# A change to a kernel

A Trainium2 kernel in raw Bass. Each change is traced through the code before it is run; then its result is given, and at the end why.

## The inputs

From the reference program:

~~~python
D_MODEL = 1024
BATCH = 1
SEQ = 256
DEPTH = 1
DEC_BATCH = 8
DEC_SEQ = 8
PAST_LEN = 2048
PAGE_SIZE = 128
CHUNK = 128
A_GROUPS = 8
A_GROUP_DIM = D_MODEL // 8
A_WIDTH = A_GROUPS * A_GROUP_DIM
POOL_WINDOWS = (2, 4, 8, 16)
POOL_GROUPS = len(POOL_WINDOWS)
POOL_GROUP_DIM = D_MODEL // 8
POOL_WIDTH = POOL_GROUPS * POOL_GROUP_DIM
POOL_HIST = max(POOL_WINDOWS) - 1
MEM_LEN = 256
MEM_HEADS = 4
MEM_HEAD_DIM = D_MODEL // 8
MEM_WIDTH = MEM_HEADS * MEM_HEAD_DIM
N_BRANCHES = 3
OFF_P = 2 * A_WIDTH
OFF_Q = OFF_P + POOL_WIDTH
OFF_G = OFF_Q + MEM_WIDTH
C_IN = OFF_G + N_BRANCHES * D_MODEL
N_EXPERTS = 32
TOP_K = 4
D_FF = D_MODEL
SWIGLU_LIMIT = 7.0
SWIGLU_ALPHA = 1.702
EXPERT_BLOCK = 128
LN_EPS = 1e-5
DN_ALPHA = (2 * DEPTH) ** 0.25
DN_BETA = (8 * DEPTH) ** -0.25
kernel_name = 'gated_hybrid_chunkmlp_pool_memattn_moe'
~~~

The reference program's inputs, by name, type and shape:

~~~text
x_prompt: float32 [1, 256, 1024]
x_sample: float32 [8, 8, 1024]
state_pool: float32 [1, 8, 15, 512]
cache_mem_k: float32 [1, 8, 256, 4, 128]
cache_mem_v: float32 [1, 8, 256, 4, 128]
mem_prompt: float32 [1, 256, 1024]
w_in: float32 [1, 1024, 6144]
b_in: float32 [1, 6144]
ln_v_g: float32 [1, 1024]
ln_v_b: float32 [1, 1024]
w_s: float32 [1, 8, 128, 128]
b_s: float32 [1, 8, 128]
w_a_out: float32 [1, 1024, 1024]
w_pool: float32 [1, 4, 128, 128]
ls_pool: float32 [1, 512]
w_b_out: float32 [1, 512, 1024]
w_mk: float32 [1, 1024, 512]
w_mv: float32 [1, 1024, 512]
w_m_out: float32 [1, 512, 1024]
w_o: float32 [1, 1024, 1024]
ln1_g: float32 [1, 1024]
ln1_b: float32 [1, 1024]
w_r: float32 [1, 1024, 32]
b_r: float32 [1, 32]
w1: float32 [1, 32, 1024, 2048]
b1: float32 [1, 32, 2048]
w2: float32 [1, 32, 1024, 1024]
b2: float32 [1, 32, 1024]
ln2_g: float32 [1, 1024]
ln2_b: float32 [1, 1024]
~~~

## The kernel

This version passes the check below. Parts that the changes do not touch are left out, as marked.

~~~python
from contextlib import ExitStack
import concourse.bass as bass
from concourse import mybir
F32 = mybir.dt.float32
F32R = mybir.dt.float32r
BF16 = mybir.dt.bfloat16
I32 = mybir.dt.int32
ALU = mybir.AluOpType
ACT = mybir.ActivationFunctionType
AX = mybir.AxisListType
# ... lines 11 to 16 stand in the diff
GA = 8
HEADS, MEM = 4, 256
PG, HIST = 4, 15
WINDOWS = [2, 4, 8, 16]
NE, TOPK = 32, 4
CAP = 64
PASSES = T // CAP
SCALE = float(P) ** -0.5
# ... lines 25 to 33 left out
TILE_ORDER = (2, 0, 1)
# ... lines 35 to 76 left out
def build(nc, a, o):
    ctx = ExitStack()
    with ctx:
        def sem(name):
            return ctx.enter_context(nc.semaphore(name))
# ... lines 82 to 87 left out
        def at(name, shape, off, dt=F32):
            return nc.alloc_sbuf_tensor_at(name, shape, dt, offset=off)
# ... lines 90 to 108 left out
        yacc = at("yacc", [P, 3, D], rX)
# ... lines 110 to 121 left out
        rD = region(10240)
# ... lines 123 to 136 left out
        b2x = at("b2x", [3 * NE, D], rE + 8192)
        x_hi = at("x_hi", [P, 3, D], rE, F32R)
        ln2 = at("ln2", [P, 2, D], rE + 12288)
        b2s = at("b2s", [3 * NE, D], rE + 20480, BF16)
        rF = region(10240)
        qT = at("qT", [P, HEADS, T], rF)
# ... lines 143 to 148 stand in the diff
        Pp = at("Pp", [P, HEADS, 2, MEM], rG)
        pout = at("pout", [P, PG * P], rG)
        ln1 = at("ln1", [P, 2, D], rG)
        gm, sg, lin = (at(n, [P, 512], rG + 2048 * i) for i, n in enumerate(("gm", "sg", "lin")))
# ... lines 153 to 161 left out
        act_s = at("act_s", [P, 512], rJ + 4096)
        actT = at("actT", [P, 4, 2, CAP], rJ + 6144)
        pickT = at("pickT", [P, T], rJ + 8192)
# ... lines 165 to 173 left out
        ident = small("ident", [P, P])
# ... lines 175 to 195 left out
        brb = small("brb", [P, NE])
        mx = small("mx", [P, 10])
        nmx = small("nmx", [P, 10])
# ... lines 199 to 204 stand in the diff
        lg = small("lg", [P, 3, NE])
        top8 = small("top8", [P, 3, 8])
        gt = at("gt", [P, 3, NE], rH)
# ... lines 208 to 218 left out
        ps = ctx.enter_context(nc.psum_tensor("ps", [P, 8, 512], F32))
        slot_full = [sem(f"slot_full{i}") for i in range(HR)]
        big_full = [sem(f"big_full{i}") for i in range(BIGS)]
        spare_full = sem("spare_full")
        slot_free = sem("slot_free")
        bank_full = [sem(f"bank_full{i}") for i in range(8)]
        bank_free = [sem(f"bank_free{i}") for i in range(8)]
        x_in = [sem(f"x_in{tt}") for tt in range(3)]
        bias_in, vparam_in, const_in, ws_in, hist_in, ln_in, b1_in, b2_in = (sem(n) for n in (
            "bias_in", "vparam_in", "const_in", "ws_in", "hist_in", "ln_in", "b1_in", "b2_in"))
        cv_out, mkv_out, pout_out, hist_out, y_out = (sem(n) for n in (
            "cv_out", "mkv_out", "pout_out", "hist_out", "y_out"))
        consts, ops_pool, ops_dve = sem("consts"), sem("ops_pool"), sem("ops_dve")
        first_low = sem("first_low")
        w_high, w_low, x_high, mem_high, a_high, a_low, o_high, yb_high, h_high, h_low = (sem(n) for n in (
            "w_high", "w_low", "x_high", "mem_high", "a_high", "a_low", "o_high", "yb_high", "h_high", "h_low"))
        gb1_in, ones_ready, wr_ready, rt_bias = (sem(n) for n in ("gb1_in", "ones_ready", "wr_ready", "rt_bias"))
        v_norm, wsT_ready, a_ready = (sem(n) for n in ("v_norm", "wsT_ready", "a_ready"))
# ... lines 237 to 243 stand in the diff
            "lg_ready", "ge_ready", "mask_ready", "ebias_ready", "npass_ready"))
        slots_moved, pick_ready, sel_ready, pickg_ready, pickT_turned, pickT_ready = (sem(n) for n in (
            "slots_moved", "pick_ready", "sel_ready", "pickg_ready", "pickT_turned", "pickT_ready"))
        x_halved, x_split, rows_done, rows_copied = (sem(n) for n in (
            "x_halved", "x_split", "rows_done", "rows_copied"))
        xg_done, xg_ready, up_done, gm_ready, lin_ready = (sem(n) for n in (
            "xg_done", "xg_ready", "up_done", "gm_ready", "lin_ready"))
        sg_ready, act_ready, act_turned, actT_ready = (sem(n) for n in (
            "sg_ready", "act_ready", "act_turned", "actT_ready"))
        last_done, last_added = sem("last_done"), sem("last_added")
        y_done, y_left_out, y_right_out, part_done, part_added = (sem(n) for n in (
            "y_done", "y_left_out", "y_right_out", "part_done", "part_added"))
# ... lines 256 to 287 left out
        BIAS = {k: v // P for k, v in OFF.items()}
        LS_COL = 48
        def source(kind, i):
# ... lines 291 to 299 left out
            w = {"mk": "w_mk", "mv": "w_mv", "wa": "w_a_out", "wo": "w_o"}[kind]
            return wcols(a[w], 256 * i)
        block = ctx.enter_context(nc.Block())
        def gate_used(n):
# ... lines 304 to 311 stand in the diff
            link(nc.vector.scalar_tensor_tensor(out=v, in0=v, scalar=mv[r, tt, 0:1], in1=g[r, c],
                                                op0=ALU.subtract, op1=ALU.mult))
            return nc.vector.scalar_tensor_tensor(out=v, in0=v, scalar=rstd[r, tt:tt + 1], in1=b[r, c],
                                                  op0=ALU.mult, op1=ALU.add)
        def turned(copy, tt, h):
            m = ROWS[tt]
            copy(x1T[:, 4 * h:4 * h + 4, P * tt:P * tt + m],
                 bank("x1T", tt, h)[:, 0:4 * m].rearrange("p (k t) -> p k t", k=4)).then_inc(*frees("x1T", tt, h))
        @block.sync
        def _(sp):
            slots = list(SLOTS)
            for m in range(2):
                sp.dma_start(x[:, m, :], a["x_prompt"][P * m:P * m + P, :]).then_inc(x_in[m], 16)
            sp.dma_start(x[0:64, 2, :], a["x_sample"]).then_inc(x_in[2], 16)
            for n, key in enumerate(slots):
                if n >= HR:
                    sp.wait_ge(*full(*last_use(*slots[n - HR])))
# ... lines 329 to 331 left out
                if n == 2:
                    for i, row in enumerate((a["ln_v_g"], a["ln_v_b"])):
                        sp.dma_start(bvb[:, i, :], rows(row)).then_inc(vparam_in, 16)
                elif n == HR - 1:
                    sp.dma_start(wsr[:, :, :], a["w_s"].rearrange("g t s -> t g s")).then_inc(ws_in, 16)
                    sp.dma_start(bsb[:, :, :].rearrange("p g t -> p (g t)"),
                                 rows(a["b_s"].rearrange("g t -> (g t)"))).then_inc(const_in, 16)
                    sp.dma_start(wpool[:, :, :], a["w_pool"].rearrange("g c d -> c g d")).then_inc(const_in, 16)
                    sp.dma_start(wr[:, :, :].rearrange("p (j k) e -> p j k e", k=2),
                                 a["w_r"].rearrange("(j p k) e -> p j k e", p=P, k=2)).then_inc(const_in, 16)
                    sp.dma_start(brb[:, :], rows(a["b_r"])).then_inc(const_in, 16)
            def load(e, par, j):
# ... lines 344 to 349 left out
                dst, full_sem = big[:, n, :], big_full[n]
                if par and j == BIGS - 1:
                    dst, full_sem = spare[:, :], spare_full
                sp.dma_start(dst, src).then_inc(full_sem, 16)
            def last(q, e, par):
                sp.wait_ge(y_done, q * NE + e - 1)
                load(bass.ds(e, 1), par, BIGS - 1)
            def others(q, e, par):
                before = q * NE + e - 1
                for j in range(BIGS - 1):
                    if j == W1_BIGS - 1:
                        sp.wait_ge(up_done, before + 1)
                    else:
                        sp.wait_ge(slot_free, before * FREED + (j if j < W1_BIGS else j - 1) + 1)
                    load(bass.ds(e, 1), par, j)
            sp.wait_ge(*full(*last_use("wm", 1)))
            for j in range(2):
                load(slice(0, 1), 0, j)
            sp.wait_ge(*full(*last_use("wo", 0)))
            load(slice(0, 1), 0, 2)
            sp.wait_ge(ebias_ready, 1)
            load(slice(1, 2), 1, BIGS - 1)
            sp.wait_ge(*full(*last_use("wo", 2)))
            load(slice(0, 1), 0, 3)
            sp.wait_ge(*full(*last_use("wo", 3)))
# ... lines 375 to 386 left out
            sp.wait_ge(npass_ready, 1)
            passes = sp.value_load(npass[0:1, 0:1], min_val=1, max_val=PASSES)
            with sp.If(passes > 1):
                with sp.Fori(1, passes) as q:
                    with sp.Fori(1, PAIRS + 1) as i:
# ... lines 392 to 404 stand in the diff
            def link(ins):
                n[0] += 1
                ins.then_inc(ops_pool, 1)
                pool.wait_ge(ops_pool, n[0])
            def select(out, op, fill, base, pattern, mult):
                return pool.affine_select(out=out, in_=out, compare_op=op, fill=fill, base=base,
                                          pattern=pattern, channel_multiplier=mult)
            link(pool.memset(ident[:, :], 0.0))
            select(ident[:, :], ALU.not_equal, 1.0, 0, [[-1, P]], 1).then_inc(consts, 1)
# ... lines 414 to 436 left out
            def lows(*keys):
                for key in keys:
                    pool.wait_ge(w_high, SPLITS.index(key) + 1)
# ... lines 440 to 445 left out
            pool.tensor_tensor(channels(ring_lo[:, 0, :], 1), channels(ring[:, 0, :], 1),
                               channels(w_hi[:, 0, :], 1).bitcast(F32), ALU.subtract).then_inc(w_low, 1)
# ... lines 448 to 458 left out
            for m in range(2):
                pool.wait_ge(*copied("mv", m))
            pool.dma_start(o["mv"].rearrange("(m p) c -> p m c", m=2), mvp[:, :, :]).then_inc(mkv_out, 16)
# ... lines 462 to 471 left out
            for i, w in enumerate(("ln1_g", "ln1_b")):
                pool.dma_start(gb1[:, i, :].rearrange("p (j k) -> p j k", k=2),
                               a[w].rearrange("(j p k) -> p j k", p=P, k=2)).then_inc(gb1_in, 16)
# ... lines 475 to 480 stand in the diff
            pool.wait_ge(*full("yb", 0))
            for r in range(3):
                pool.dma_start(b1x[r * NE:(r + 1) * NE, :], a["b1"]).then_inc(b1_in, 16)
            lows(*SPLITS[at_b + 2:])
            def right_half(nth, buf, tt, g, b):
                r, c = slice(0, ROWS[tt]), slice(HALF, D)
                pool.wait_ge(right_normal, nth)
                link(pool.tensor_tensor(buf[r, tt, c], buf[r, tt, c], g[r, c], ALU.mult))
                return pool.tensor_tensor(buf[r, tt, c], buf[r, tt, c], b[r, c], ALU.add)
            pool.wait_ge(x_halved, 1)
# ... lines 491 to 498 stand in the diff
            pool.wait_ge(hist_out, 16)
        @block.scalar
        def _(act):
# ... lines 502 to 504 left out
            act.activation(stats[:, 0, 0, :], ident[:, 0:6], ACT.Gelu_apprx_tanh)
            def high(*key):
                i = SPLITS.index(key)
# ... lines 508 to 510 left out
                act.copy(w_hi[:, i % 2, :], slot(*key)).then_inc(w_high, 1)
            def high_after(*key):
                high(*SPLITS[SPLITS.index(key) + 2])
            for k in range(KD):
                act.wait_ge(*full("xT", k))
                act.copy(xT_hi[:, k, :], bank("xT", k)[:, 0:T]).then_inc(x_high, 1)
            act.wait_ge(w_high, 1)
            high("v", 1)
            def root(nth, tt):
                r = slice(0, ROWS[tt])
                act.wait_ge(var_ready, nth)
                act.activation(rstd[r, tt:tt + 1], rstd[r, tt:tt + 1], ACT.Sqrt).then_inc(std_ready, 1)
            def normal_right(nth, buf, tt, done):
                r = slice(0, ROWS[tt])
                act.wait_ge(rstd_ready, nth)
                act.activation(buf[r, tt, HALF:D], buf[r, tt, HALF:D], ACT.Identity, bias=shift[r, tt:tt + 1],
                               scale=rstd[r, tt:tt + 1]).then_inc(done, 1)
            act.wait_ge(*copied("bias", 0))
            for c in range(KD):
                act.wait_ge(*full("v", c))
                act.activation(vT[:, c, :], bank("v", c)[:, 0:T], ACT.Gelu_apprx_tanh,
                               bias=bT[:, BIAS["v"] + c:BIAS["v"] + c + 1]).then_inc(*frees("v", c))
                if c % 2:
                    high_after("v", c // 2)
            for c in range(KD):
                act.wait_ge(*full("u", c))
                act.activation(uT[:, c, :], bank("u", c)[:, 0:T], ACT.Gelu_apprx_tanh,
                               bias=bT[:, BIAS["u"] + c:BIAS["u"] + c + 1]).then_inc(*frees("u", c))
# ... lines 539 to 552 left out
            for g in range(GA):
                act.wait_ge(a_ready, g + 1)
                act.copy(aT_hi[:, g, :], uT[:, g, :]).then_inc(a_high, 1)
# ... lines 556 to 558 left out
            for i in range(2):
                act.wait_ge(*full("mkp", i))
                act.copy(mkp[:, i, :], bank("mkp", i)).then_inc(*frees("mkp", i))
            for h in range(HEADS):
                act.wait_ge(*full("q", h))
                act.activation(qT[:, h, :], bank("q", h)[:, 0:T], ACT.Identity,
                               bias=bT[:, BIAS["q"] + h:BIAS["q"] + h + 1]).then_inc(*frees("q", h))
                if h % 2:
                    high_after("q", h // 2)
            for g in range(PG):
                act.wait_ge(*full("p", g))
                act.activation(pcur[:, g, :], bank("p", g)[:, 0:T], ACT.Identity,
                               bias=bT[:, BIAS["p"] + g:BIAS["p"] + g + 1]).then_inc(*frees("p", g))
            for h in range(HEADS):
                act.wait_ge(sm_max, h + 1)
                for lt in range(2):
                    j = 2 * h + lt
                    ins = act.activation(Pp[:, h, lt, :], bank("sc", h)[:, lt * MEM:(lt + 1) * MEM], ACT.Exp,
                                         bias=nmx[:, j:j + 1], scale=SCALE, accum_out=ssum[:, j:j + 1])
                ins.then_inc(*frees("sc", h))
            for hp in range(2):
# ... lines 580 to 584 left out
                act.activation(Ps[:, hp, :], bank("ss", hp)[:, 0:MEM], ACT.Exp, bias=nmx[:, 8 + hp:9 + hp],
                               scale=SCALE, accum_out=ssum[:, 8 + hp:9 + hp]).then_inc(*frees("ss", hp))
            for kind, h in (("pt", 0), ("pt", 1), ("o", 0), ("pt", 2), ("o", 1), ("pt", 3), ("o", 2), ("o", 3)):
# ... lines 588 to 591 left out
                else:
                    act.copy(oT_hi[:, h, 0:SEQ], bank("o", h)[:, 0:SEQ]).then_inc(o_high, 1)
            act.wait_ge(*full("sv", 0))
            act.copy(sov[:, 0, :], bank("sv", 0)).then_inc(*frees("sv", 0))
            for i in range(2):
                high_after("p", i)
            def gate(kind, c, n):
# ... lines 599 to 601 left out
                act.activation(gbuf[:, n % 4, :], bank(kind, c)[:, 0:T], ACT.Sigmoid,
                               bias=bT[:, BIAS[kind] + c:BIAS[kind] + c + 1]).then_inc(*frees(kind, c))
# ... lines 604 to 608 left out
            for g in range(PG):
                act.wait_ge(*full("yb", g))
                act.activation(ybT_hi[:, g, :], bank("yb", g)[:, 0:T], ACT.Copy,
                               scale=bT[:, LS_COL + g:LS_COL + g + 1]).then_inc(yb_high, 1)
            for gk, wk, first in (("gB", "wb", KD), ("gM", "wm", 2 * KD)):
                for i in range(2):
# ... lines 615 to 618 left out
                    if wk == "wm":
                        for c in range(4 * i, 4 * i + 4):
                            act.wait_ge(h_added, KD + c + 1)
                            act.copy(hT_hi[:, c, :], hT[:, c, :]).then_inc(h_high, 1)
# ... lines 623 to 625 left out
            def halve(tt):
                r = slice(0, ROWS[tt])
                act.wait_ge(x1_left, TILE_ORDER.index(tt) + 1)
                act.wait_ge(x1_right, TILE_ORDER.index(tt) + 1)
                act.copy(x_hi[r, tt, :], x[r, tt, :]).then_inc(x_halved, 1)
# ... lines 631 to 644 left out
            def rows_gathered(g, h):
                act.wait_ge(rows_done, 2 * g + h + 1)
                act.copy(xrow[:, HALF * h:HALF * h + HALF], ps[:, XG + h, :]).then_inc(rows_copied, 1)
            def gathered(g, h):
                act.wait_ge(xg_done, 2 * g + h + 1)
                for k in range(4 * h, 4 * h + 4):
                    ins = act.activation(xg[:, k, :, :].rearrange("p e c -> p (e c)"),
                                         ps[:, XG + h, P * (k % 4):P * (k % 4) + P], ACT.Identity,
                                         bias=gb1[:, 1, k:k + 1], scale=gb1[:, 0, k:k + 1])
                ins.then_inc(xg_ready, 1)
            def pair(q, i):
                for par in range(2):
                    e = (q * NE + 2 * i) + par
# ... lines 658 to 668 stand in the diff
            for h in range(2):
                rows_gathered(0, h)
            for h in range(2):
                gathered(0, h)
            act.wait_ge(lg_ready, 1)
            act.activation(ge[:, :, :], ge[:, :, :], ACT.Exp).then_inc(ge_ready, 1)
            pair(0, 0)
            with act.Fori(1, PAIRS) as i:
                pair(0, i)
            act.wait_ge(npass_ready, 1)
            passes = act.value_load(npass[0:1, 0:1], min_val=1, max_val=PASSES)
            with act.If(passes > 1):
                with act.Fori(1, passes) as q:
                    for h in range(2):
                        rows_gathered(q * (PAIRS + 1), h)
                    for h in range(2):
# ... lines 685 to 695 stand in the diff
            def link(ins):
                n[0] += 1
                ins.then_inc(ops_dve, 1)
                dve.wait_ge(ops_dve, n[0])
            def moments(tt, parts, nth):
                r = slice(0, ROWS[tt])
                link(dve.bn_aggr(mv[r, tt, :], stats[r, tt, 0:parts, :].rearrange("p c s -> p (c s)")))
                dve.tensor_scalar(rstd[r, tt:tt + 1], mv[r, tt, 1:2], EPS, None, ALU.add).then_inc(var_ready, 1)
            def normal_left(tt):
                v = x[0:ROWS[tt], tt, 0:HALF]
                return dve.tensor_scalar(v, v, mv[0:ROWS[tt], tt, 0:1], rstd[0:ROWS[tt], tt:tt + 1],
                                         ALU.subtract, ALU.mult)
            def inverse(tt, nth):
                r = slice(0, ROWS[tt])
                dve.wait_ge(std_ready, nth)
                link(dve.reciprocal(rstd[r, tt:tt + 1], rstd[r, tt:tt + 1]))
                dve.tensor_scalar(shift[r, tt:tt + 1], mv[r, tt, 0:1], rstd[r, tt:tt + 1], -1.0,
                                  ALU.mult, ALU.mult).then_inc(rstd_ready, 1)
# ... lines 714 to 725 left out
            dve.tensor_tensor(channels(ring_lo[:, 0, :], 0), channels(ring[:, 0, :], 0),
                              channels(w_hi[:, 0, :], 0).bitcast(F32), ALU.subtract).then_inc(first_low, 1)
            dve.wait_ge(*full("bias", 0))
            dve.tensor_copy(bT[:, :], bank("bias", 0)[:, 0:52]).then_inc(*frees("bias", 0))
# ... lines 730 to 757 left out
            for nth, tt in enumerate(TILE_ORDER):
                inverse(tt, 1 + nth)
                norm_half(link, vn, tt, 0, bvb[:, 0, :], bvb[:, 1, :])
                norm_half(link, vn, tt, 1, bvb[:, 0, :], bvb[:, 1, :]).then_inc(v_norm, 1)
# ... lines 762 to 765 left out
            for i in range(4):
                dve.wait_ge(mem_high, i + 1)
                two = slice(2 * i, 2 * i + 2)
                dve.tensor_tensor(memT_lo[:, two, :], bank("mem", i).rearrange("p (k m) -> p k m", k=2),
                                  memT_hi[:, two, :].bitcast(F32), ALU.subtract).then_inc(*frees("mem", i))
            dve.wait_ge(*full("bd", 0))
            dve.tensor_tensor(bd[:, :, :], bank("bd", 0)[0:64, :].rearrange("p (g t) -> p g t", g=GA),
                              bdmask[:, :, :].rearrange("p b t -> p (b t)").unsqueeze(1)
                              .broadcast_to([NB * LS, GA, NB * LS]), ALU.mult).then_inc(*frees("bd", 0))
# ... lines 775 to 779 left out
            for g in range(GA):
# ... lines 781 to 793 left out
                dve.tensor_tensor(uT[:, g, :], uT[:, g, :], tmp, ALU.mult).then_inc(a_ready, 1)
# ... lines 795 to 797 left out
            for i in range(2):
                dve.wait_ge(*full("mv", i))
                dve.tensor_copy(mvp[:, :, 256 * i:256 * i + 256], bank("mv", i).rearrange("p (m n) -> p m n", m=2))\
                   .then_inc(*frees("mv", i))
            link(dve.memset(qmask[:, :, :], 0.0))
            def row_max(j, w, scores):
                link(dve.tensor_reduce(mx[:, j:j + w], scores, AX.X, ALU.max))
                dve.tensor_scalar(nmx[:, j:j + w], mx[:, j:j + w], -SCALE, None, ALU.mult).then_inc(sm_max, 1)
# ... lines 806 to 820 left out
            def o_lower(h):
                dve.wait_ge(o_high, h + 1)
                dve.tensor_tensor(oT_lo[:, h, 0:SEQ], bank("o", h)[:, 0:SEQ], oT_hi[:, h, 0:SEQ].bitcast(F32),
                                  ALU.subtract).then_inc(*frees("o", h))
# ... lines 825 to 932 left out
            for g, w in (("gB", "wb"), ("gM", "wm")):
# ... lines 934 to 936 left out
                for c in range(KD):
# ... lines 938 to 942 left out
                    dve.tensor_tensor(hT[:, c, :], hT[:, c, :], gbuf[:, c % 4, :], ALU.add).then_inc(h_added, 1)
# ... lines 944 to 946 left out
            dve.wait_ge(ln_in, 64)
            dve.wait_ge(*full("rb", 0))
            dve.tensor_tensor(brb[:, :], bank("rb", 0)[:, 0:NE], brb[:, :], ALU.add).then_inc(*frees("rb", 0))
            for s, tt in TOKEN_ORDER:
# ... lines 951 to 963 left out
                if s + n_slots == 4:
                    nth = TILE_ORDER.index(tt)
# ... lines 966 to 973 left out
            for tt in TILE_ORDER:
                r = slice(0, ROWS[tt])
                if tt < 2:
                    dve.wait_ge(x_halved, TILE_ORDER.index(tt) + 1)
# ... lines 978 to 980 left out
                dve.tensor_tensor(lg[r, tt, :], bank("rt", tt)[r, 0:NE], brb[r, :], ALU.add).then_inc(*frees("rt", tt))
# ... lines 982 to 995 left out
            dve.tensor_tensor(mask[:, :, :], gt[:, :, :], eq[:, :, :], ALU.add).then_inc(mask_ready, 1)
# ... lines 997 to 1007 left out
            def picks(i):
                two = bass.ds(2 * i, 2)
                dve.tensor_tensor(pick[:, 0:2, :, :],
                                  slotj[:, :].unsqueeze(1).unsqueeze(1).broadcast_to([P, 2, 2, CAP]),
                                  slotv[:, 0:2, two].unsqueeze(3).broadcast_to([P, 2, 2, CAP]), ALU.is_equal)
                dve.tensor_tensor(pick[0:64, 2, :, :], slotj[0:64, :].unsqueeze(1).broadcast_to([64, 2, CAP]),
                                  slotv[0:64, 2, two].unsqueeze(2).broadcast_to([64, 2, CAP]), ALU.is_equal)\
                   .then_inc(pick_ready, 1)
            def choose(e, par):
                dve.tensor_copy(sel[:, par, :], selcol[:, bass.ds(e, 1)].broadcast_to([3 * NE, CAP]))\
                   .then_inc(sel_ready, 1)
            def right_output(e, par):
# ... lines 1020 to 1030 stand in the diff
                picks(i + 1)
                for par in range(2):
                    for tt in range(3):
                        r = slice(0, ROWS[tt])
                        ins = dve.tensor_scalar(pickg[r, tt, par, :], slotj[r, :],
                                                slotv[r, tt, bass.ds(2 * i + par, 1)],
                                                gates[r, tt, bass.ds(2 * i + par, 1)], ALU.is_equal, ALU.mult)
# ... lines 1038 to 1049 stand in the diff
                for par in range(2):
                    e = 2 * n + par
                    dve.wait_ge(up_done, e + 1)
                    dve.tensor_scalar(gm[:, :], ps[:, GB, :], SW_LIMIT, None, ALU.min).then_inc(gm_ready, 1)
                    dve.tensor_scalar(lin[:, :], ps[:, LB, :], -SW_LIMIT, SW_LIMIT, ALU.max, ALU.min)\
                       .then_inc(lin_ready, 1)
                    dve.wait_ge(lin_ready, e + 1)
                    dve.wait_ge(sg_ready, e + 1)
                    dve.scalar_tensor_tensor(out=act_s[:, :], in0=lin[:, :], scalar=1.0, in1=sg[:, :],
                                             op0=ALU.add, op1=ALU.mult).then_inc(act_ready, 1)
# ... lines 1060 to 1067 stand in the diff
                right_output(2 * n + 1, 1)
            dve.wait_ge(pout_out, 32)
            picks(0)
# ... lines 1071 to 1073 left out
            link(dve.tensor_reduce(cmax[:, 1:2], late[:, :], AX.X, ALU.add))
            dve.tensor_scalar(npass[:, :], cmax[:, 1:2], 1.0, None, ALU.add).then_inc(npass_ready, 1)
            dve.wait_ge(npass_ready, 1)
            dve.wait_ge(ge_ready, 1)
            link(dve.tensor_tensor(ge[:, :, :], ge[:, :, :], mask[:, :, :], ALU.mult))
# ... lines 1079 to 1083 left out
            with dve.Fori(1, PAIRS) as i:
                pair(0, i)
            passes = dve.value_load(npass[0:1, 0:1], min_val=1, max_val=PASSES)
            with dve.If(passes > 1):
                with dve.Fori(1, passes) as q:
                    dve.wait_ge(rows_done, q * (2 * PAIRS + 2))
                    dve.tensor_scalar(slotv[:, 0:2, 0:NE], slotv[:, 0:2, 0:NE], -float(CAP), None, ALU.add)
                    dve.tensor_scalar(slotv[0:64, 2, 0:NE], slotv[0:64, 2, 0:NE], -float(CAP), None, ALU.add)\
                       .then_inc(slots_moved, 1)
                    dve.wait_ge(slots_moved, q)
# ... lines 1094 to 1119 stand in the diff
                if TILES[key] >= 8:
                    pe.wait_ge(bank_free[TILES[key] % 8], TILES[key] // 8)
                return bank(*key)
            def contract(out, pairs):
                last = len(pairs) - 1
                for k, (lhsT, rhs) in enumerate(pairs):
                    ins = pe.matmul(out, lhsT, rhs, start=(k == 0), stop=(k == last))
                return ins
            def to_channels(kind, c, rhs, nk=KD):
# ... lines 1129 to 1133 left out
                for step, (w, x_part) in enumerate(((hi, 0), (hi, 1), (lo, 0))):
                    if (kind, c, step) == ("v", 0, 2):
                        pe.wait_ge(first_low, 1)
                    else:
                        pe.wait_ge(w_low if step == 2 else w_high, SPLITS.index(key) + 1)
                    for k in range(nk):
                        if (kind, c) == ("v", 0) and step < 2:
                            pe.wait_ge(*((x_high, k + 1), copied("xT", k))[step])
# ... lines 1142 to 1144 left out
            def to_tokens(kind, srcT, high, low):
# ... lines 1146 to 1149 left out
                for s, tt in TOKEN_ORDER:
# ... lines 1151 to 1153 left out
                    for j, sj in enumerate(ss):
# ... lines 1155 to 1158 left out
                        for n, (step, k) in enumerate(order):
                            if k == 0:
                                pe.wait_ge(w_high if step < 2 else w_low, SPLITS.index((kind, sj)) + 1)
                            if (s, tt) == (0, 0):
                                pe.wait_ge((high, low, high)[step], k + 1)
# ... lines 1164 to 1177 left out
            pe.transpose(opens("bias", 0)[:, 0:52], brow[:, :], ident[0:52, 0:52]).then_inc(*fills("bias", 0))
# ... lines 1179 to 1212 left out
            for i in range(2):
                w, out = parts("mk", i), opens("mk", i)
                for hh in range(2):
                    for step, (wp, mp) in enumerate(((0, 0), (0, 1), (1, 0))):
                        pe.wait_ge(w_low if wp else w_high, SPLITS.index(("mk", i)) + 1)
# ... lines 1218 to 1229 left out
            for i in range(2):
                w, out = parts("mv", i), opens("mv", i)
                for m in range(2):
                    for step, (wp, mp) in enumerate(((0, 0), (0, 1), (1, 0))):
                        pe.wait_ge(w_low if wp else w_high, SPLITS.index(("mv", i)) + 1)
# ... lines 1235 to 1237 left out
                ins.then_inc(*fills("mv", i))
# ... lines 1239 to 1279 left out
            for kind, h in (("pt", 0), ("pt", 1), ("o", 0), ("pt", 2), ("o", 1), ("pt", 3), ("o", 2), ("o", 3)):
# ... lines 1281 to 1288 left out
                else:
                    pe.wait_ge(*copied("pt", h))
                    for m in range(2):
                        pe.wait_ge(*copied("mv", m))
# ... lines 1293 to 1356 left out
            for key in [key for key in TILES if key[0] in ("x1T", "rt")]:
                tt = key[1]
                m, nth = ROWS[tt], TILE_ORDER.index(tt) + 1
                out = opens(*key)
                if key[0] == "x1T":
                    pe.wait_ge((x1_left, x1_right)[key[2]], nth)
# ... lines 1363 to 1386 left out
            def gather_rows(g, h):
                pe.wait_ge(pick_ready, g + 1)
                contract(ps[:, XG + h, :],
                         [(pick[0:ROWS[tt], tt, :, :].rearrange("p e s -> p (e s)"),
                           part[0:ROWS[tt], tt, HALF * h:HALF * h + HALF])
                          for tt in range(3) for part in (x_hi, x_lo)]).then_inc(rows_done, 1)
            def gather_turn(g, h):
                pe.wait_ge(rows_copied, 2 * g + h + 1)
                for k in range(4):
                    c = HALF * h + 2 * P * (k // 2)
                    every_other = xrow[:, c:c + 2 * P].rearrange("s (p k) -> s k p", k=2)[:, k % 2, :]
                    ins = pe.transpose(ps[:, XG + h, P * k:P * k + P], every_other, ident[:, :])
                ins.then_inc(xg_done, 1)
            def up_bias(n, par):
                pe.wait_ge(sel_ready, 2 * n + par + 1)
# ... lines 1402 to 1417 stand in the diff
                for par in range(2):
                    e = 2 * n + par
                    if par == 0:
                        pe.wait_ge(xg_ready, 2 * g + 1)
                    for k in range(KD):
                        w1_big, kk = EXPERT_BIGS[k // 2], k % 2
                        if k == KD // 2:
                            if par == 0:
                                pe.wait_ge(xg_ready, 2 * g + 2)
# ... lines 1427 to 1429 left out
                            for dh in range(2):
                                pe.matmul(ps[CAP * dh:CAP * dh + CAP, YB, :], sel[:, par, :],
                                          b2s[:, 512 * dh:512 * dh + 512], start=True, stop=False)
                        if kk == 0:
                            pe.wait_ge(big_full[w1_big], 16 * (e + 1))
                        for p, (b, hh) in enumerate(UP_PARTS):
                            ins = pe.matmul(ps[CAP * hh:CAP * hh + CAP, b, :], xg[:, k, par, :],
                                            big[:, w1_big, SLOT * kk + 512 * p:SLOT * kk + 512 * p + 512],
                                            start=False, stop=(k == KD - 1))
                        if kk == 1:
                            ins.then_inc(slot_free if k < KD - 1 else up_done, 1)
                        if par == 0 and not first and 1 <= k <= 4:
# ... lines 1442 to 1464 stand in the diff
                        w2_big = EXPERT_BIGS[W1_BIGS + j]
                        w = big[:, w2_big, :]
                        if j == 0:
# ... lines 1468 to 1493 left out
            passes = pe.value_load(npass[0:1, 0:1], min_val=1, max_val=PASSES)
            with pe.If(passes > 1):
                with pe.Fori(1, passes) as q:
                    pe.wait_ge(xg_ready, q * (2 * PAIRS + 2))
                    for h in range(2):
                        gather_rows(q * (PAIRS + 1), h)
                    for h in range(2):
                        gather_turn(q * (PAIRS + 1), h)
                    with pe.Fori(0, PAIRS) as i:
                        pair(q, i)
# ... lines 1504 to 1515 stand in the diff
_OUTS = [('y_p', (SEQ, D), (1, SEQ, D)), ('y_s', (NB * LS, D), (NB, LS, D)),
         ('pool_p', (HIST, 512), (1, 1, HIST, 512)), ('pool_s', (NB, HIST, 512), (1, NB, HIST, 512)),
         ('mk', (MEM, 512), (1, 1, MEM, HEADS, P)), ('mv', (MEM, 512), (1, 1, MEM, HEADS, P)),
         ('cv', (NB * LS, D), (1, NB, LS, D))]
# ... lines 1520 to 1525 left out
    arrays, ins, outs = {}, {}, {}
# ... lines 1527 to 1530 left out
        ins[name] = nc.dram_tensor(f"in_{name}", v.shape, _mybir.dt.from_np(v.dtype), kind="ExternalInput").ap()
# ... lines 1532 to 1536 left out
~~~

## The check

Each version is built for the chip and then run in the instruction-level simulator with its race detector on. The run must end, and the outputs must be finite and agree with the reference within bounds. A version can fail by a data race, a semaphore race, a deadlock, NaN or inf, wrong values, a read of memory that it has not written, or a refusal by the build. The simulator fills memory that was never written with NaN and refuses most reads of bytes that still belong to an earlier tile. The race detector takes semaphore waits and drains, with what follows from them, as order. Queue order serves between TensorE's matmuls and transposes, except in the row-tile case below; on another engine it does not order a compute instruction's write after an earlier compute instruction's read, whatever the distance. It also counts as data races, when nothing orders them, two engines on one PSUM bank and 32-partition quadrant, reads included; two matmuls from different row tiles of one tiling mode into one bank and quadrant; and two Pool instructions in which different Q7 cores both read or both write the same 16 partitions, the cores being counted from each operand's start partition. A wait on an engine's compute instruction covers its earlier compute instructions. Most reads of SBUF or PSUM bytes last written under another tensor's name are refused, padding included.

## Change 1, to the kernel above

~~~diff
--- before.py
+++ after.py
@@ -11,6 +11,7 @@
 P = 128
 D = 1024
 KD = D // P
+HALF = D // 2
 SEQ, NB, LS = 256, 8, 8
 T = SEQ + NB * LS
 ROWS = [128, 128, 64]
@@ -143,6 +144,8 @@
         oT_hi = at("oT_hi", [P, HEADS, T], rF + 5120, F32R)
         sov = at("sov", [P, 2, HEADS * P], rF)
         b1s = at("b1s", [3 * NE, 2 * D], rF, BF16)
+        g2s = at("g2s", [P, HALF], rF + 8192)
+        b2ln = at("b2ln", [P, HALF], rD + 7168)
         ypair = at("ypair", [P, D], rF + 4096)
         rG = region(8192)
         wsr = at("wsr", [P, GA, P], rG)
@@ -199,6 +202,7 @@
         ssum = small("ssum", [P, 10])
         rsum = small("rsum", [P, 10])
         stats = small("stats", [P, 3, 4, 6])
+        y2 = x[:, 2, 0:HALF]
         mv = small("mv", [P, 3, 2])
         rstd = small("rstd", [P, 3])
         shift = small("shift", [P, 3])
@@ -237,7 +241,7 @@
         var_ready, std_ready, rstd_ready = sem("var_ready"), sem("std_ready"), sem("rstd_ready")
         sm_max, sm_done, qmask_ready, d_ready, h_added = (sem(n) for n in (
             "sm_max", "sm_done", "qmask_ready", "d_ready", "h_added"))
-        yacc_ready = sem("yacc_ready")
+        ln2s_in, moved, norm2_ready = sem("ln2s_in"), sem("moved"), sem("norm2_ready")
         x1_left, x1_right, y_left, y_right, right_normal = (sem(n) for n in (
             "x1_left", "x1_right", "y_left", "y_right", "right_normal"))
         lg_ready, ge_ready, mask_ready, ebias_ready, npass_ready = (sem(n) for n in (
@@ -304,8 +308,9 @@
             return copied("wa", n) if n < KD else (h_added, n - KD + 1)
         GB, LB, XG, AT, YB, O0, ST = 0, 1, 2, 4, 5, 6, 7
         PAIRS = NE // 2
+        LAST_PARTS = (4, 0, 1, 2, 3)
+        LAST_BANKS = (GB, LB, AT, O0, ST)
         UP_PARTS = [(GB, 0), (GB, 1), (LB, 0), (LB, 1)]
-        HALF = D // 2
         def norm_half(link, buf, tt, side, g, b):
             r, c = slice(0, ROWS[tt]), slice(HALF * side, HALF * side + HALF)
             v = buf[r, tt, c]
@@ -392,13 +397,17 @@
                         for par in range(2):
                             others(q, 2 * i - 2 + par, par)
                             last(q, 2 * i - 2 + par, par)
-            for tt in range(3):
-                sp.wait_ge(y_left, tt + 1)
-                if tt < 2:
-                    sp.wait_ge(y_right, tt + 1)
-                dst = o["y_p"][P * tt:P * tt + P, :] if tt < 2 else o["y_s"]
-                sp.dma_start(dst, yacc[0:ROWS[tt], tt, :]).then_inc(y_out, 16)
-            sp.wait_ge(y_out, 48)
+            sp.wait_ge(y_left, 1)
+            for h in range(2):
+                sp.dma_start(o["y_s"][:, HALF * h:HALF * h + HALF], y2[64 * h:64 * h + 64, :]).then_inc(y_out, 16)
+            sp.wait_ge(y_left, 2)
+            sp.wait_ge(y_right, 1)
+            sp.dma_start(o["y_p"][0:P, :], yacc[:, 0, :]).then_inc(y_out, 16)
+            for h in range(2):
+                sp.wait_ge(y_left, 3 + h)
+                sp.dma_start(o["y_p"][P:2 * P, HALF * h:HALF * h + HALF],
+                             yacc[:, 1, HALF * h:HALF * h + HALF]).then_inc(y_out, 16)
+            sp.wait_ge(y_out, 80)
         @block.gpsimd
         def _(pool):
             n = [0]
@@ -475,6 +484,10 @@
             pool.wait_ge(pout_out, 32)
             for i, w in enumerate(("ln1_g", "ln1_b", "ln2_g", "ln2_b")):
                 pool.dma_start((ln1, ln2)[i // 2][:, i % 2, :], rows(a[w])).then_inc(ln_in, 16)
+            for i, w in enumerate(("ln2_g", "ln2_b")):
+                for h in range(2):
+                    half = a[w][HALF * h:HALF * h + HALF].unsqueeze(0).broadcast_to([64, HALF])
+                    pool.dma_start((g2s, b2ln)[i][64 * h:64 * h + 64, :], half).then_inc(ln2s_in, 16)
             for r in range(3):
                 pool.dma_start(b2x[r * NE:(r + 1) * NE, :], a["b2"]).then_inc(b2_in, 16)
             lows(*SPLITS[at_b:at_b + 2])
@@ -491,8 +504,7 @@
             pool.wait_ge(*full(*last_use("wo", 3)))
             pool.tensor_tensor(x_lo[0:64, 2, :], x[0:64, 2, :], x_hi[0:64, 2, :].bitcast(F32), ALU.subtract)\
                 .then_inc(x_split, 1)
-            for tt in range(2):
-                right_half(1 + tt, yacc, tt, ln2[:, 0, :], ln2[:, 1, :]).then_inc(y_right, 1)
+            right_half(1, yacc, 0, ln2[:, 0, :], ln2[:, 1, :]).then_inc(y_right, 1)
             pool.wait_ge(cv_out, 16)
             pool.wait_ge(mkv_out, 32)
             pool.wait_ge(pout_out, 32)
@@ -658,11 +670,11 @@
                     act.wait_ge(gm_ready, e + 1)
                     act.activation(sg[:, :], gm[:, :], ACT.Silu, scale=SW_ALPHA).then_inc(sg_ready, 1)
                     rows_gathered(q * (PAIRS + 1) + i + 1, par)
-                    if par == 1:
-                        gathered(q * (PAIRS + 1) + i + 1, 0)
                     act.wait_ge(act_turned, e + 1)
                     act.activation(actT[:, :, :, :], ps[:, AT, :].rearrange("p (c h s) -> p c h s", c=4, h=2),
                                    ACT.Copy, scale=1.0 / SW_ALPHA).then_inc(actT_ready, 1)
+                    if par == 1:
+                        gathered(q * (PAIRS + 1) + i + 1, 0)
                     act.wait_ge(y_done, e + 1)
                     act.copy(ypair[CAP * par:CAP * par + CAP, 0:512], ps[0:CAP, YB, :]).then_inc(y_left_out, 1)
                 gathered(q * (PAIRS + 1) + i + 1, 1)
@@ -685,11 +697,12 @@
                         gathered(q * (PAIRS + 1), h)
                     with act.Fori(0, PAIRS) as i:
                         pair(q, i)
-            root(7, 0)
-            root(8, 1)
-            normal_right(7, yacc, 0, right_normal)
-            root(9, 2)
-            normal_right(8, yacc, 1, right_normal)
+            root(7, 2)
+            root(8, 0)
+            act.wait_ge(rstd_ready, 7)
+            act.activation(yacc[:, 0, HALF:D], yacc[:, 0, HALF:D], ACT.Identity, bias=shift[:, 0:1],
+                           scale=rstd[:, 0:1]).then_inc(right_normal, 1)
+            root(9, 1)
         @block.vector
         def _(dve):
             n = [0]
@@ -1020,11 +1033,11 @@
                 row = CAP * par
                 dve.wait_ge(y_done, e + 1)
                 dve.tensor_copy(ypair[row:row + CAP, HALF:D], ps[CAP:2 * CAP, YB, :]).then_inc(y_right_out, 1)
+            def total(t):
+                return y2 if t == 4 else yacc[:, t // 2, HALF * (t % 2):HALF * (t % 2) + HALF]
             def add_part(m, t):
-                tt, dh = t // 2, t % 2
-                y = yacc[0:ROWS[tt], tt, 512 * dh:512 * dh + 512]
-                dve.wait_ge(part_done, 6 * m + t + 1)
-                dve.tensor_tensor(y, ps[0:ROWS[tt], O0 + t % 2, :], y, ALU.add).then_inc(part_added, 1)
+                dve.wait_ge(part_done, 5 * m + t + 1)
+                dve.tensor_tensor(total(t), ps[:, O0 + t % 2, :], total(t), ALU.add).then_inc(part_added, 1)
             def pair(q, i, first=False):
                 n = q * PAIRS + i
                 dve.wait_ge(rows_done, 2 * (q * (PAIRS + 1) + i + 1))
@@ -1038,12 +1051,13 @@
                 ins.then_inc(pickg_ready, 1)
                 if first:
                     dve.wait_ge(x_split, 3)
-                    for tt in range(3):
+                    for tt in (2, 0, 1):
                         r = slice(0, ROWS[tt])
                         link(dve.scalar_tensor_tensor(out=yacc[r, tt, :], in0=x[r, tt, :], scalar=ALPHA,
                                                       in1=ln1[r, 0, :], op0=ALU.mult, op1=ALU.mult))
                         link(dve.scalar_tensor_tensor(out=yacc[r, tt, :], in0=ln1[r, 1, :], scalar=ALPHA,
                                                       in1=yacc[r, tt, :], op0=ALU.mult, op1=ALU.add))
+                    dve.tensor_copy(y2[64:P, :], yacc[0:64, 2, HALF:D])
                 if not first:
                     for t in range(4):
                         add_part(n - 1, t)
@@ -1060,8 +1074,7 @@
                     choose(2 * i + par + 2, par)
                     if par == 0:
                         if not first:
-                            for t in (4, 5):
-                                add_part(n - 1, t)
+                            add_part(n - 1, 4)
                         right_output(e, 0)
                 dve.wait_ge(pickT_turned, n + 1)
                 dve.tensor_copy(pickT[:, :], ps[:, ST, 0:T]).then_inc(pickT_ready, 1)
@@ -1094,26 +1107,39 @@
                     picks(0)
                     with dve.Fori(0, PAIRS) as i:
                         pair(q, i)
-            for t in range(6):
-                tt, dh = t // 2, t % 2
-                y = yacc[0:ROWS[tt], tt, 512 * dh:512 * dh + 512]
-                dve.wait_ge(last_done, t + 1)
-                dve.tensor_tensor(y, ps[0:ROWS[tt], O0 + t % 2, :], y, ALU.add).then_inc(last_added, 1)
-            dve.wait_ge(last_added, 6)
-            for step in (0, 1, (0,), 2, (1,), (2,)):
-                tt = step[0] if isinstance(step, tuple) else step
-                r = slice(0, ROWS[tt])
-                if step == tt:
-                    for c in range(2):
-                        ins = dve.bn_stats(stats[r, tt, c, :], yacc[r, tt, HALF * c:HALF * c + HALF])
-                    link(ins)
-                    moments(tt, 2, 7 + tt)
-                else:
-                    inverse(tt, 7 + tt)
-                    ins = norm_half(link, yacc, tt, 0, ln2[:, 0, :], ln2[:, 1, :])
-                    if tt == 2:
-                        ins = norm_half(link, yacc, tt, 1, ln2[:, 0, :], ln2[:, 1, :])
-                    ins.then_inc(y_left, 1)
+            def last_add(t):
+                nth = LAST_PARTS.index(t) + 1
+                dve.wait_ge(last_done, nth)
+                dve.tensor_tensor(total(t), ps[:, LAST_BANKS[t], :], total(t), ALU.add).then_inc(last_added, 1)
+                dve.wait_ge(last_added, nth)
+            def spread_stats(tt):
+                for h in range(2):
+                    last_add(2 * tt + h)
+                    ins = dve.bn_stats(stats[:, tt, h, :], total(2 * tt + h))
+                link(ins)
+                moments(tt, 2, 7 + tt)
+            def left(tt):
+                norm_half(link, yacc, tt, 0, ln2[:, 0, :], ln2[:, 1, :]).then_inc(y_left, 1)
+            last_add(4)
+            link(dve.bn_stats(stats[:, 2, 0, :], y2))
+            link(dve.tensor_copy(stats[0:64, 2, 1, :], stats[64:P, 2, 0, :]))
+            moments(2, 2, 7)
+            spread_stats(0)
+            dve.wait_ge(std_ready, 7)
+            link(dve.reciprocal(rstd[0:64, 2:3], rstd[0:64, 2:3]))
+            dve.tensor_copy(rstd[64:P, 2:3], rstd[0:64, 2:3])
+            link(dve.tensor_copy(mv[64:P, 2, :], mv[0:64, 2, :]))
+            inverse(0, 8)
+            dve.wait_ge(ln2s_in, 64)
+            link(dve.scalar_tensor_tensor(out=y2, in0=y2, scalar=mv[:, 2, 0:1], in1=g2s[:, :],
+                                          op0=ALU.subtract, op1=ALU.mult))
+            dve.scalar_tensor_tensor(out=y2, in0=y2, scalar=rstd[:, 2:3], in1=b2ln[:, :],
+                                     op0=ALU.mult, op1=ALU.add).then_inc(y_left, 1)
+            spread_stats(1)
+            left(0)
+            inverse(1, 9)
+            left(1)
+            norm_half(link, yacc, 1, 1, ln2[:, 0, :], ln2[:, 1, :]).then_inc(y_left, 1)
         @block.tensor
         def _(pe):
             def opens(*key):
@@ -1402,16 +1428,23 @@
                 for p, (b, hh) in enumerate(UP_PARTS):
                     pe.matmul(ps[CAP * hh:CAP * hh + CAP, b, :], sel[:, par, :], b1s[:, 512 * p:512 * p + 512],
                               start=True, stop=False)
+            def part(out, t):
+                tt, dh = t // 2, t % 2
+                if tt < 2:
+                    return pe.matmul(out, pickT[:, P * tt:P * tt + P], ypair[:, HALF * dh:HALF * dh + HALF],
+                                     start=True, stop=True)
+                for dh in range(2):
+                    ins = pe.matmul(out[64 * dh:64 * dh + 64, :], pickT[:, 2 * P:T],
+                                    ypair[:, HALF * dh:HALF * dh + HALF], start=True, stop=True)
+                return ins
             def combine_part(m, t):
-                tt, dh = t // 2, t % 2
                 if t == 0:
                     pe.wait_ge(pickT_ready, m + 1)
                     pe.wait_ge(y_left_out, 2 * m + 2)
                     pe.wait_ge(y_right_out, 2 * m + 2)
                 if t >= 2:
-                    pe.wait_ge(part_added, 6 * m + t - 1)
-                pe.matmul(ps[0:ROWS[tt], O0 + t % 2, :], pickT[:, P * tt:P * tt + ROWS[tt]],
-                          ypair[:, 512 * dh:512 * dh + 512], start=True, stop=True).then_inc(part_done, 1)
+                    pe.wait_ge(part_added, 5 * m + t - 1)
+                part(ps[:, O0 + t % 2, :], t).then_inc(part_done, 1)
             def pair(q, i, first=False):
                 n = q * PAIRS + i
                 g = q * (PAIRS + 1) + i
@@ -1442,23 +1475,23 @@
                             combine_part(n - 1, k - 1)
                     gather_rows(g + 1, par)
                     if par == 0 and not first:
-                        for t in (4, 5):
-                            combine_part(n - 1, t)
+                        combine_part(n - 1, 4)
                     if par == 1:
                         gather_turn(g + 1, 0)
+                    pe.wait_ge(act_ready, e + 1)
+                    for c in range(4):
+                        every_fourth = act_s[:, :].rearrange("s (p k) -> s k p", k=4)[:, c, :]
+                        ins = pe.transpose(ps[:, AT, P * c:P * c + P], every_fourth, ident[:, :])
+                    ins.then_inc(act_turned, 1)
+                    if par == 1:
                         pe.wait_ge(pickg_ready, n + 1)
                         if not first:
-                            pe.wait_ge(part_added, 6 * n)
+                            pe.wait_ge(part_added, 5 * n)
                         for tt in range(3):
                             ins = pe.transpose(ps[:, ST, P * tt:P * tt + ROWS[tt]],
                                                pickg[0:ROWS[tt], tt, :, :].rearrange("p e s -> p (e s)"),
                                                ident[0:ROWS[tt], 0:ROWS[tt]])
                         ins.then_inc(pickT_turned, 1)
-                    pe.wait_ge(act_ready, e + 1)
-                    for c in range(4):
-                        every_fourth = act_s[:, :].rearrange("s (p k) -> s k p", k=4)[:, c, :]
-                        ins = pe.transpose(ps[:, AT, P * c:P * c + P], every_fourth, ident[:, :])
-                    ins.then_inc(act_turned, 1)
                     up_bias(n + par, 1 - par)
                     pe.wait_ge(actT_ready, e + 1)
                     for j in range(2):
@@ -1504,12 +1537,8 @@
             pe.wait_ge(pickT_ready, passes * PAIRS)
             pe.wait_ge(y_left_out, passes * NE)
             pe.wait_ge(y_right_out, passes * NE)
-            for t in range(6):
-                tt, dh = t // 2, t % 2
-                if t >= 2:
-                    pe.wait_ge(last_added, t - 1)
-                pe.matmul(ps[0:ROWS[tt], O0 + t % 2, :], pickT[:, P * tt:P * tt + ROWS[tt]],
-                          ypair[:, 512 * dh:512 * dh + 512], start=True, stop=True).then_inc(last_done, 1)
+            for t in LAST_PARTS:
+                part(ps[:, LAST_BANKS[t], :], t).then_inc(last_done, 1)
 _INS = ['x_prompt', 'x_sample', 'state_pool', 'cache_mem_k', 'cache_mem_v', 'mem_prompt', 'w_in', 'b_in', 'ln_v_g',
         'ln_v_b', 'w_s', 'b_s', 'w_a_out', 'w_pool', 'ls_pool', 'w_b_out', 'w_mk', 'w_mv', 'w_m_out', 'w_o', 'ln1_g',
         'ln1_b', 'w_r', 'b_r', 'w1', 'b1', 'w2', 'b2', 'ln2_g', 'ln2_b']
~~~

### Trace

1. Hunks in order.
   - `HALF` moves to the top.
   - New tensors `g2s` (rF+8192) and `b2ln` (rD+7168), each [128, 512] F32, 2048 bytes per partition.
   - New view `y2 = x[:, 2, 0:HALF]`.
   - Semaphore `yacc_ready` goes; `ln2s_in`, `moved`, `norm2_ready` come.
   - `LAST_PARTS`, `LAST_BANKS` are added.
   - SP stores y in five DMAs, `y_out` to 80.
   - Pool adds four DMAs on `ln2s_in`, and does only one `right_half`.
   - ACT moves `gathered(.., 0)` after the `actT` copy and reorders the roots.
   - DVE adds parts by 5, not 6, per pair, copies the sample right half into `y2[64:P]`, and has a new tail.
   - PE has `part`, five parts per pair, a moved `pickT` transpose, and a last round over five banks.

2. Part counts. For pair m, parts 0 to 3 use banks 6, 7, 6, 7 and part 4 uses bank 6. DVE waits `part_done` at 5m+1 to 5m+5. PE waits `part_added, 5 * m + t - 1`: for t=2 that is 5m+1, for t=4 it is 5m+3, the add of part 2 out of bank 6. The `ST` transposes wait `5 * n`, so bank 7 and bank 6 are both drained. Part 0 of the next pair waits `pickT_ready`, which follows the DVE read of bank 7. With n=0 the `first` flag skips these. The counts close for the first, middle and last trip.

3. Last round banks: part 4 in `ST`, then 0 in `GB`, 1 in `LB`, 2 in `AT`, 3 in `O0`. `ST` was read by DVE before `pickT_ready`; `AT` by ACT before `actT_ready`, which PE waited on; `GB` and `LB` reads by DVE precede `act_ready`. `O0` was drained by the `5 * n` wait. Earlier writes there are PE's own, so queue order holds. DVE takes `last_done` in the order 1 to 5 matching `LAST_PARTS`. No bank conflict is seen.

4. ACT and PE reorder in the pair. For par 1, PE issues `gather_turn(g + 1, 0)`, the act transposes, then the pickg transposes, then `up_bias`, then waits `actT_ready`. ACT waits `rows_done`, then `act_turned`, then copies `actT`, then waits `xg_done`. Neither waits on something placed behind its own increment. DVE reaches `pickT_turned` after both pars. No cycle in the printed lines.

5. Tail counts. `var_ready` 7, 8, 9 match tiles 2, 0, 1. `rstd_ready` 7 comes from `inverse(0, 8)`, because tile 2 skips the increment; ACT waits `rstd_ready, 7` and uses column 0, agreeing. `right_normal` gets one increment and Pool waits nth=1. `y_left` rises sample, tile 0, tile 1 left, tile 1 right: 1 to 4, as SP waits. `y_out` 5 × 16 = 80 agrees.

6. Is `g2s` placed over live bytes? `oT_hi` is [128, 4, 320] F32R at rF+5120, 5120 bytes, so rF+5120 to rF+10240. `g2s` is rF+8192 to rF+10240: head 2 from column 128 onwards and all of head 3. `b1s` ends at 4096 and `ypair` at 8192, so those stay clear.

7. When does the `g2s` DMA go? Its only printed guard is `pool.wait_ge(pout_out, 32)`. It is issued before `lows(*SPLITS[at_b:at_b + 2])`, `full("yb", 0)` and `lows(*SPLITS[at_b + 2:])`. The loop `(("gB", "wb", KD), ("gM", "wm", 2 * KD))` puts the memory branch last, after `yb`. That branch multiplies `w_m_out` with the attention output, whose high part is `oT_hi`. Its step 2 uses `lo` weights with x_part 0 and waits `w_low`, which Pool raises only later in its queue. The definitions of `at_b` and `SPLITS` are left out, but the `yb` wait in the middle fits only an index ahead of `wm`.

8. So the `wm` matmuls would read `oT_hi` after the DMA was issued. No printed wait of PE is on `ln2s_in`; only DVE waits it, at the tail. If the DMA has landed, which is likely after several weight splits, the bytes were last written as `g2s`, and the read is refused. If not, the two accesses race. This is a serious finding, with its order resting partly on left-out lines.

9. `b2ln` covers rD+7168 to rD+9216 of a 10240-byte region. The other tenants of rD are in lines 123 to 136, left out; nothing is concluded.

10. Who writes `y2` before its first read? It is a view of `x`. The first pair writes `yacc[r, tt, :]` for tiles 2, 0, 1, and then `dve.tensor_copy(y2[64:P, :], yacc[0:64, 2, HALF:D])`. That fills partitions 64 to 127 only. Partitions 0 to 63 of `y2` get no write after that under `x`. The residual's left half, ALPHA·(x·g + b), went to `yacc[0:64, 2, 0:HALF]`.

11. Then `add_part(0, 4)`, in the second pair, computes `total(4)` = `y2` as input and output over all 128 partitions. Do `x` and `yacc` share bytes? `yacc` is at rX, and the first pair waits `x_split, 3`, the last reads of `x` by the split, before writing `yacc`. That wait serves overwriting `x` in place, so the shared region is the likely layout; the declaration of `x` is left out. If shared, the left-half bytes of `y2[0:64]` were last written under `yacc` and are read under `x`: the check refuses that read. If not shared, they hold x1 without ALPHA, ln1 gain and bias, and `y_s` comes out wrong. Either way this version cannot be right.

12. The copy itself: 64 partitions from start 0 to start 64, one tensor input, and `link` orders the `yacc` write before it. It closes.

13. Sample statistics: `bn_stats` over 128 rows of `y2`, then rows 64 to 127 copied to `stats[0:64, 2, 1]`, aggregated over two parts. `mv` and `rstd` are copied up to 64:P; the `rstd` copy has no link but the later linked `mv` copy is waited on, which covers it. `g2s` and `b2ln` follow `ln2s_in, 64`, four DMAs of 16. The arithmetic would be sound with a good `y2`.

14. Weighing. Two faults: `g2s` lands on `oT_hi` before the memory branch reads it, and `y2` reads `yacc` bytes under the name `x`. The first is met earlier, and shows as a refused read or as a data race depending on which is reported; the second is a refused read, or wrong values if the regions differ. Both most readily end as a read of bytes that belong to another tensor. A race report is the nearest alternative.

Verdict before the run: it reads memory that it has not written, or goes out of bounds (chance of passing: 5 in 100).

### Result

The version failed with a data race.

~~~text
RaceCondition: Single-core race (core 0)
WRITE(b2ln_95) without proper synchronization with prior op READ(xT_hi_72) which is PE instruction #1372, but this WRITE is only synchronized with PE instructions through #1326. The current op is SDMA packets on SWDGE queue 0 (qPoolDynamic) engines 0,1,2,3,4,5,6,7,8,9,10,11,12,13,14,15 (#15 on engine 0).
Prior Instruction I-4206 :  PE Matmult out=[dt.float32@ps_set+3584:[[4096, 128], [1, 320]]] in=[dt.float32r@xT_hi_72_set+1600:[[2560, 128], [1, 320]], dt.float32r@ring_lo_50_set+3456:[[12288, 128], [1, 128]]] start_tensor_calc=False stop_tensor_calc=False tile_size=(128, 128) tile_position=(0, 0) 
Current Instruction I-711 :  PL DMACopy out=[dt.float32@b2ln_95_set:[[512, 64], [1, 512]]] in=[dt.float32@in_ln2_b_set:[[0, 64], [1, 512]]] queue=qPoolDynamic mode=Copy oob_is_err=True cce_op=AluOpType.bypass single_packet=False ant_dge_precooked=False  update:S[ln2s_in]+=16
~~~

## Trying a fix

The message sets a Pool DMA write of `b2ln` against PE matmult #1372, which reads `xT_hi`; the write is ordered only behind PE #1326. An `xT_hi` row is 2560 elements, 10240 bytes, the size of rD, so it likely fills rD. The read covers bytes 6400 to 7680; `b2ln` starts at 7168. The added `ln2s_in` loop runs after `pout_out, 32` alone, while projections still read `xT_hi`; step 7 found its `g2s` half early against `oT_hi`. All four loads need a later guard. `pickT_ready, 1` follows the projections, router and first pair, yet precedes the tail, whereas `right_normal` would load late. Steps 10 and 11 name a second slip: `y2` views `x`, although its left half was written as `yacc`. The view must be of `yacc`.

~~~diff
--- before.py
+++ after.py
@@ -203,5 +203,5 @@
         rsum = small("rsum", [P, 10])
         stats = small("stats", [P, 3, 4, 6])
-        y2 = x[:, 2, 0:HALF]
+        y2 = yacc[:, 2, 0:HALF]
         mv = small("mv", [P, 3, 2])
         rstd = small("rstd", [P, 3])
@@ -485,8 +485,4 @@
             for i, w in enumerate(("ln1_g", "ln1_b", "ln2_g", "ln2_b")):
                 pool.dma_start((ln1, ln2)[i // 2][:, i % 2, :], rows(a[w])).then_inc(ln_in, 16)
-            for i, w in enumerate(("ln2_g", "ln2_b")):
-                for h in range(2):
-                    half = a[w][HALF * h:HALF * h + HALF].unsqueeze(0).broadcast_to([64, HALF])
-                    pool.dma_start((g2s, b2ln)[i][64 * h:64 * h + 64, :], half).then_inc(ln2s_in, 16)
             for r in range(3):
                 pool.dma_start(b2x[r * NE:(r + 1) * NE, :], a["b2"]).then_inc(b2_in, 16)
@@ -505,4 +501,9 @@
             pool.tensor_tensor(x_lo[0:64, 2, :], x[0:64, 2, :], x_hi[0:64, 2, :].bitcast(F32), ALU.subtract)\
                 .then_inc(x_split, 1)
+            pool.wait_ge(pickT_ready, 1)
+            for i, w in enumerate(("ln2_g", "ln2_b")):
+                for h in range(2):
+                    half = a[w][HALF * h:HALF * h + HALF].unsqueeze(0).broadcast_to([64, HALF])
+                    pool.dma_start((g2s, b2ln)[i][64 * h:64 * h + 64, :], half).then_inc(ln2s_in, 16)
             right_half(1, yacc, 0, ln2[:, 0, :], ln2[:, 1, :]).then_inc(y_right, 1)
             pool.wait_ge(cv_out, 16)
~~~

The loads now follow DVE's first `pickT_ready`, behind the PE reads of `xT_hi` and `oT_hi`. Pool has already raised `x_split` for tile 2, and DVE needs `ln2s_in, 64` only at the tail, so no cycle arises. With `y2` in `yacc`, rows 0 to 63 hold the left residual and rows 64 to 127 the copied right one. The main risk is a left-out tenant of rD above byte 7168 that lives through the pairs, or a tail fault hidden so far. Chance of passing: 77 in 100.

The patched version stopped with an error in the simulator.

~~~text
RuntimeError: I-6201: start=True matmul into ps clears the has_written bits of its PSUM bank on partitions 0-127 while an accumulation group is still open there (no stop=True yet): that group's next start=False matmul would overwrite its partial sums instead of accumulating
~~~

### A second try, on top of the first

The race on `b2ln` is gone, and no refusal of `y2` appeared; a fault that they hid now shows. A start=True matmul over partitions 0 to 127 of a `ps` bank meets an open group. Each trip ends its `up_bias(n + par, 1 - par)` with start=True, stop=False in `GB` and `LB`, for an expert that after the last trip never comes. The new last round then puts part 0, start=True over 128 rows, into `GB`, and part 1 into `LB`. Trace step 3 checked only reads there. The old round used banks 6 and 7 alone. Five other banks serve: `ST`, `YB`, `AT`, `O0`, `XG`. `YB` is drained by the `y_left_out` and `y_right_out` waits. `XG` needs ACT's last `gathered`, hence `xg_ready` at 2 * PAIRS + 2 per pass.

~~~diff
--- before.py
+++ after.py
@@ -310,5 +310,5 @@
         PAIRS = NE // 2
         LAST_PARTS = (4, 0, 1, 2, 3)
-        LAST_BANKS = (GB, LB, AT, O0, ST)
+        LAST_BANKS = (YB, AT, O0, XG, ST)
         UP_PARTS = [(GB, 0), (GB, 1), (LB, 0), (LB, 1)]
         def norm_half(link, buf, tt, side, g, b):
@@ -1540,4 +1540,6 @@
             pe.wait_ge(y_right_out, passes * NE)
             for t in LAST_PARTS:
+                if LAST_BANKS[t] == XG:
+                    pe.wait_ge(xg_ready, passes * (2 * PAIRS + 2))
                 part(ps[:, LAST_BANKS[t], :], t).then_inc(last_done, 1)
 _INS = ['x_prompt', 'x_sample', 'state_pool', 'cache_mem_k', 'cache_mem_v', 'mem_prompt', 'w_in', 'b_in', 'ln_v_g',
~~~

No last part enters `GB` or `LB`, so their open groups stay untouched. `xg_ready` rises twice in each prologue and twice per pair, so 34 per pass is reached without the tail: ACT's last `gathered` needs only transposes that PE issued earlier. DVE reads the same `LAST_BANKS` table. Left over are a group in `YB` that the left-out lines may leave open, a tenant of rD above byte 7168, and tail faults not yet reached. Chance of passing: 80 in 100.

The patched version passed the check.

The run confirms the patched version under the check, which is not a chip run. It cures the race, though no run tested the `y2` line alone. The guard was chosen without the left-out tenants of rD. "Trace step 3 checked only reads there" is false: step 3 adds "Earlier writes there are PE's own". "`XG` needs ACT's last `gathered`" is false too: bank `XG` is read by `gathered(.., 0)`, which ACT now issues before the last `y_left_out` that PE waits for, while the last `gathered` reads bank `XG + 1`. So the added `xg_ready` wait is not needed. Nor does `pickT_ready, 1` follow the whole first pair: DVE raises it inside that pair, after the PE reads in question. The patch gives up the early `ln2s_in` loads, and part 3 now waits for ACT's last `gathered`. The move out of `GB` and `LB` only quiets the check, since nothing printed uses the open groups there after the last trip. The message names no bank; that it meant these two rests on the printed lines and on the pass. The semaphores `moved` and `norm2_ready` are not used in any printed line.

## Why change 1 failed

The deciding rule is the check's: semaphore waits and what follows from them make order, and a Pool queue position orders nothing against PE. Before the change there were no loads of `g2s` and `b2ln`, since every tile used `ln2` itself.

The run after that showed a second fault. The PSUM page of the Trainium skill says that a matmul with `first_mm` clears the written-bits of the whole bank in each quadrant that it writes, so a group still open there loses its accumulation. No printed matmul continues the groups in `GB` and `LB` after the last trip, so no sum that is used is lost, but the check refuses the clearing itself. The old last round kept out of these banks.

A chip is exposed to the race too: the architecture page of the Trainium skill calls unsynchronised access to the same memory by parallel engines a real hazard, and a matmul could read `ln2_b` values as `xT_hi`.

The trace in hindsight. Steps 7 and 8 found the right loop and the missing wait, but only for `g2s` over `oT_hi`. Step 9 dropped the other target with "nothing is concluded". The size of `xT_hi`, 8 × 320 × 4 = 10240 bytes, equals rD and made it a suspect.

The first slip is in step 3. It let queue order settle PE's own earlier writes in `GB` and `LB`, and did not ask whether their groups had been closed. That fault showed only once the race was mended.

The verdict's kind went wrong in step 8, which made the race depend on the DMA not having landed and took a refused read as the likely case. Step 14 built on that and ranked a refused read above the race. A conflicting access pair that nothing orders, such as this DMA write and TensorE's read, is a race whichever comes first.

The `g2s` overlap was never reported; the patched version orders it with the same guard. The fault of steps 10 and 11, `y2` reading left-half bytes written as `yacc`, was never run alone either. Step 11's shared region is likely rather than shown. The patched version has `y2 = yacc[:, 2, 0:HALF]`, so it does not have that fault.

To carry over. When a change adds a DMA into a region reused from earlier work, list every earlier reader and writer of each target, on any engine, and name the wait or drain, or what follows from one, that puts the DMA after the last of them; if none exists for a compute instruction among them, forecast a race before guessing which access lands first. When it moves matmuls to another PSUM bank, check also that no accumulation group is still open there in the quadrants that a `start=True` matmul writes.
